# A change to a kernel

A Trainium2 kernel in raw Bass. Each change is traced through the code before it is run; then its result is given, and at the end why.

## The inputs

From the reference program:

~~~python
D_MODEL = 1024
BATCH = 1
SEQ = 256
DEPTH = 2
CHUNK = 64
Q_BLOCK = 128
N_BRANCHES = 3
BRANCH_WIDTH = 512
SB_HEADS = 8
SB_HEAD_DIM = BRANCH_WIDTH // SB_HEADS
CONV_CHANNELS = BRANCH_WIDTH
CONV_WIDTH = 31
GLA_HEADS = 4
GLA_KEY_DIM = BRANCH_WIDTH // 2
GLA_VALUE_DIM = BRANCH_WIDTH
GLA_HEAD_K = GLA_KEY_DIM // GLA_HEADS
GLA_HEAD_V = GLA_VALUE_DIM // GLA_HEADS
GLA_GATE_RANK = 16
GLA_GATE_TAU = 16.0
D_FF = 2816
NORM_EPS = 1e-6
IN_WIDTHS = (
    BRANCH_WIDTH, BRANCH_WIDTH, BRANCH_WIDTH,
    2 * CONV_CHANNELS,
    GLA_KEY_DIM, GLA_KEY_DIM, GLA_VALUE_DIM,
    GLA_VALUE_DIM,
    GLA_GATE_RANK,
    N_BRANCHES * D_MODEL,
)
IN_WIDTH = sum(IN_WIDTHS)
MEM_LEN = 256
HEAD_DIM = 64
LRU_WIDTH = 256
LRU_BLOCKS = 4
LRU_BLOCK = LRU_WIDTH // LRU_BLOCKS
CONV_WIDTH_2 = 4
LRU_C = 8.0
FOX_HEADS = 8
FOX_WIDTH = FOX_HEADS * HEAD_DIM
RET_HEADS = 4
RET_WIDTH = RET_HEADS * HEAD_DIM
MIX_WIDTH = LRU_WIDTH + FOX_WIDTH + RET_WIDTH
IN_WIDTH_2 = sum(SPLIT_SIZES)
def setup_inputs(seed=0):
    out = dict(first_inputs(seed))
    for name, value in second_inputs(seed + 1).items():
        if name != "x":
            out[name + "_2"] = value
    return out
def setup_inputs(seed=0):
    import zlib
    import numpy as np
    out = dict(_drawn_inputs(seed))
    spreads = {}
    factors = {'conv_ln_b': 2.773,
     'gla_b_alpha': 7.75,
     'post_mix_g_2': 4.241,
     'conv_b_2': 3.51,
     'b_rg_2': 8.0,
     'b_ig_2': 8.0,
     'pre_cross_g_2': 4.788,
     'post_cross_g_2': 4.456,
     'mem_norm_g_2': 2.884,
     'pre_ffn_g_2': 3.739,
     'post_ffn_g_2': 5.347}
    for name, (base, spread) in spreads.items():
        noise = np.random.default_rng([zlib.crc32(name.encode()), seed]).standard_normal(out[name].shape)
        drawn = base * np.exp(spread * noise) if base else spread * noise
        out[name] = __import__('jax').numpy.asarray(drawn.astype(out[name].dtype))
    for name, factor in factors.items():
        out[name] = (out[name] * factor).astype(out[name].dtype)
    return out
~~~

## The kernel

This version passes the check below. Parts that the changes do not touch are left out, as marked.

~~~python
from contextlib import ExitStack
import numpy as np
import concourse.bass as bass
from concourse import mybir
F32 = mybir.dt.float32
F32R = mybir.dt.float32r
I32 = mybir.dt.int32
U16 = mybir.dt.uint16
ALU = mybir.AluOpType
ACT = mybir.ActivationFunctionType
AX = mybir.AxisListType
P = 128
DEPTH = 2
T = 256
TT = T // P
D = 1024
# ... lines 17 to 25 left out
BW = 512
# ... lines 27 to 29 left out
TAU = 16.0
CW2 = 4
PAD2 = CW2 - 1
# ... lines 33 to 77 left out
PACK_A = {"conv_w": (0, 4 * CW), "conv_b": (124, 4), "ln_g": (128, 4), "ln_b": (132, 4), "gla_g": (136, 4),
# ... lines 79 to 83 left out
class Signals:
# ... lines 85 to 87 left out
    def _sem(self, stage):
        if stage not in self.sems:
            self.sems[stage] = self.make(stage)
        return self.sems[stage]
    def done(self, stage, step):
        steps = self.seen.setdefault((stage, self.layer), [])
        assert step not in steps, (stage, step)
        steps.append(step)
        return self._sem(stage), 1
    def after(self, stage, step, layer):
        if not self.counted:
            return self._sem(stage), layer + 1
        steps = self.counted[stage, layer]
        return self._sem(stage), sum(len(self.counted.get((stage, m), ())) for m in range(layer)) + steps.index(step) + 1
# ... lines 102 to 104 left out
def _program(ctx, nc, d, out, counted):
    def sb(name, shape, dt=F32):
        return ctx.enter_context(nc.sbuf_tensor(name, shape, dt))
    def sem(name):
        return ctx.enter_context(nc.semaphore(name))
    S = Signals(sem, counted)
    done, after = S.done, S.after
# ... lines 112 to 130 left out
    scratch = sb("scratch", [P, SCRATCH])
# ... lines 132 to 142 left out
    ss_in, std_in, rstd_in = column(TT), column(TT), column(TT)
# ... lines 144 to 179 left out
    halves = halves_f.bitcast(U16).rearrange("p (t b n) -> p t b n", t=TT, b=2)
    halves_T = halves_T_f.bitcast(U16).rearrange("p (t m n) -> p t m n", t=TT, m=4)
    joined = joined_f.rearrange("p (i t) -> p i t", i=2)
    planes = lambda w: w.bitcast(U16).rearrange("p (t b n) -> p t b n", t=TT, b=2)
    planes_T = lambda w: w.bitcast(U16).rearrange("p (t m n) -> p t m n", t=TT, n=P)
    conv_planes, conv_planes_T = planes(merged_f[:, 0:1024]), planes_T(merged_f[:, 1024:2048])
    sg_tail = sg[:, 1, :, :].rearrange("p t n -> p (t n)")
    gq_planes, gq_planes_T = planes(sg_tail[:, 0:512]), planes_T(sg_tail[:, 512:1024])
    sb_planes, sb_planes_T = planes(sg_tail), planes_T(pairbuf)
# ... lines 189 to 195 left out
    rstd_half, rstd_eighth = column(TT), column(TT)
# ... lines 197 to 200 left out
    fq = fqk_f[:, 0:1024].rearrange("p (t n) -> p t n", t=TT)
    fk = fqk_f[:, 1024:2048].rearrange("p (t n) -> p t n", t=TT)
    rqk = fq
    rope = fk
    ret_s = fqk_f.rearrange("p (h n) -> p h n", h=4)
    fqkT_f = b_mem(2048)
    fqT = fqkT_f[:, 0:1024].rearrange("p (c t) -> p c t", c=4)
    fkT = fqkT_f[:, 1024:2048].rearrange("p (c t) -> p c t", c=4)
    kmT = fqkT_f.rearrange("p (c m) -> p c m", c=KD)
    fvrT_f = b_mem(2048)
# ... lines 211 to 216 stand in the diff
    fl_f = b_mem(1024)
    fl = fl_f.rearrange("p (h s) -> p h s", h=4)
    fpT_f = b_mem(1024)
    fpT = fpT_f.rearrange("p (b t) -> p b t", b=8)
    vm = b_mem(2048).rearrange("p (m n) -> p m n", m=TT)
    lxT = b_mem(2 * (T + PAD2)).rearrange("p (c t) -> p c t", c=2)
    lyT = b_mem(512)
# ... lines 224 to 231 left out
    lxy = pairbuf.rearrange("p (t n) -> p t n", t=TT)
# ... lines 233 to 245 left out
    raw_landed = [sem(f"raw_landed{i}") for i in range(RAW_RING)]
    high_ready, low_ready, unit_done = sem("high_ready"), sem("low_ready"), sem("unit_done")
    gains_loaded, post_loaded, pack_loaded = sem("gains_loaded"), sem("post_gain_loaded"), sem("pack_loaded")
    ident_loaded, x_loaded = sem("ident_loaded"), [sem(f"x_loaded{t}") for t in range(TT)]
    x_ready, sq_in, std_ready, rstd_ready = sem("x_ready"), sem("sq_in"), sem("std_ready"), sem("rstd_ready")
    x_turned, hT_hi_ready, hT_ready = sem("x_turned"), sem("hT_hi_ready"), sem("hT_ready")
    gains_turned, gains_ready = sem("gains_turned"), sem("gains_ready")
    sq_out, sq_bias, std_out_ready, rstd_out_ready = sem("sq_out"), sem("sq_bias"), sem("std_out"), sem("rstd_out")
    weighted = sem("out_weighted")
# ... lines 255 to 260 stand in the diff
    pe_free = sem("pe_free")
    class Layer:
        def __init__(self, block, l):
            self.l = l
# ... lines 265 to 283 left out
    def mixed(L, k, stage):
        return lambda t, h: ((unit_done, L.unit(k)) if not h else
                             (unit_done, L.unit(k) + 1) if t else after(stage, "t0", L.l))
# ... lines 287 to 295 left out
        S.layer = L.l
# ... lines 297 to 301 left out
    def _(sp):
        def unit(L, k, halves):
            u = L.unit(k)
            if u == 1:
                sp.wait_ge(x_loaded[0], 16)
            if u >= RAW_RING:
                sp.wait_ge(unit_done, u - RAW_RING + 1)
            for dst, src in halves:
                sp.dma_start(dst, src).then_inc(raw_landed[u % RAW_RING], 16)
        def rows(w, l, k0, n, c0, width):
            return w[bass.ds(l, 1), k0:k0 + n * P, c0:c0 + width].rearrange("o (k p) n -> p (o k) n", p=P)
        def square(L, k, w, k0, c0):
            dst = raw[:, L.unit(k) % RAW_RING, :].rearrange("p (k n) -> p k n", k=4)
            unit(L, k, [(dst[:, 2 * i:2 * i + 2, :], rows(w, L.l, k0 + 2 * P * i, 2, c0, 512)) for i in range(2)])
# ... lines 316 to 329 left out
        def turn_halves(L, n, c):
            sp.wait_ge(halves_ready, L.turns(n, c))
            for t in range(TT):
                sp.dma_start_transpose(halves_T[:, t, :, :], halves[:, t, :, :].rearrange("p b n -> p (b n)")).then_inc(
                    halves_turned, 16)
        def ffn(L, n, k0, wg, wu, wd, ffn_ahead=None):
# ... lines 336 to 357 left out
        def turn_planes(out, src, turned):
            for t in range(TT):
                sp.dma_start_transpose(out[:, t, :, :], src[:, t, :, :].rearrange("p b n -> p (b n)")).then_inc(turned, 16)
        for l in range(DEPTH):
# ... lines 362 to 364 left out
            for n, c0 in enumerate(A_CHUNKS.values()):
                for kh in range(2):
# ... lines 367 to 372 left out
                    if k == U_FFN + 10:
                        sp.wait_ge(*after("conv_glu", "planes", l))
                        turn_planes(conv_planes_T, conv_planes, conv_turned)
                    if k == U_FFN + 13:
                        sp.wait_ge(*after("gla_decay", "planes", l))
                        turn_planes(gq_planes_T, gq_planes, gla_q_turned)
            for b in A_SECTIONS:
                for half in range(2):
                    for kh in range(2):
                        square(L, k, d["w_in"], 512 * kh, A_GATES + b * D + 512 * half)
                        k += 1
                        if k == U_FFN + 18:
                            sp.wait_ge(*after("sb_planes", "q", l))
                            turn_planes(sb_planes_T, sb_planes, sb_turned)
                        if k == U_FFN + 20:
                            sp.wait_ge(*after("sb_planes", "k", l))
                            turn_planes(sb_planes_T, sb_planes, sb_turned)
# ... lines 390 to 398 left out
        for l in range(DEPTH):
            L = enter(Layer("B", l))
            k = 0
            for n, c0 in enumerate(B_CHUNKS.values()):
# ... lines 403 to 408 stand in the diff
                        k += 1
            for name in ("w_cv_2", "w_ck_2"):
                for half in range(2):
                    for kh in range(2):
# ... lines 413 to 422 left out
        for t in range(TT):
            for h in range(2):
                sp.wait_ge(x_ready, 4 * (6 * DEPTH - 1) + 2 * t + h + 1)
                sp.dma_start(out[0, t * P:(t + 1) * P, 512 * h:512 * h + 512],
                             x[:, t, 512 * h:512 * h + 512]).then_inc(stored, 16)
        sp.wait_ge(stored, 16 * 2 * TT)
    @block.tensor
    def _(pe):
# ... lines 431 to 433 left out
        def products(left, tiles, parts, bank, start, stop, before=None, halves=1, mark=None, before_low=None,
                     rows=range(TT)):
            hi, lo = left
            passes = ((hi, 0), (hi, 1), (lo, 0))
            steps = [(i, n) for i in range(len(tiles)) for n in range(3)]
            if before_low:
                steps = [(i, n) for i in range(len(tiles)) for n in (0, 1)] + [(i, 2) for i in range(len(tiles))]
            for t in rows:
                for half in range(halves):
                    for i, n in steps:
# ... lines 444 to 451 left out
                        mm = nc.tensor.matmul(bank(t, half), act[:, tiles[i], t * P:(t + 1) * P], w,
                                              start=start and (i, n) == steps[0], stop=stop and (i, n) == steps[-1])
# ... lines 454 to 465 left out
        def square(L, k, left, first, bank, start, stop, before=None, mark=None):
# ... lines 467 to 469 left out
        def first_pair(L, j, k, second, banks, bank_free=lambda t: None):
# ... lines 471 to 505 left out
        def rows_lead(L, j, before=lambda t, i: None):
            def step(t, i):
# ... lines 508 to 514 left out
        def turn(src, banks, blocks=4):
            for c in range(blocks):
                for t in range(TT):
                    at = (c % 2) * T + t * P
                    mm = nc.tensor.transpose(ps[:, banks + c // 2, at:at + P], src[:, t, c * P:(c + 1) * P], ident)
            return mm
# ... lines 521 to 583 left out
        def gla_updates(l):
# ... lines 585 to 588 left out
            for half in range(2):
                rows = slice(64 * half, 64 * half + 64)
# ... lines 591 to 599 left out
        def gla_reads(l):
            pe.wait_ge(*after("gla_state", "last", l))
            pe.sem_inc(pe_free, 1)
            for e in range(2):
                rows = slice(64 * e, 64 * e + 64)
# ... lines 605 to 611 left out
        def gla_turn(l):
            pe.wait_ge(*after("gla_out", "gated", l))
            turn(go_f.rearrange("p (t n) -> p t n", t=TT), 6).then_inc(*done("gla_out_turned", "turned"))
        def sb_logits(l, c):
            pe.wait_ge(*after("sb_planes", "kT", l))
            if c:
                pe.wait_ge(*after("sb_keep", f"copied{c - 1}", l))
            else:
                pe.wait_ge(*after("gla_out", "rows", l))
# ... lines 621 to 655 left out
        def conv_rows(l):
# ... lines 657 to 661 left out
            mm.then_inc(*done("conv_rows", "rows"))
        def conv_normed(l):
            pe.wait_ge(*after("conv_norm", "normed1", l))
            pe.wait_ge(*after("sb_keep", "exponent3", l))
            turn(conv_n, 4).then_inc(*done("conv_normed", "turned"))
# ... lines 667 to 675 left out
        def mixer_a(L):
            l, k = L.l, U_FFN
            evicted = list(A_CHUNKS)
            steps = {("conv_g", 1): [gla_alpha], ("gla_v", 0): [gla_decays], ("gla_r", 0): [gla_updates],
# ... lines 680 to 698 left out
            for i, b in enumerate(A_SECTIONS):
                for half in range(2):
                    if i:
                        pe.wait_ge(*after("merge", f"branch{i - 1}_{half}", l))
                    else:
                        pe.wait_ge(*after("sb_in", "v" if half else "k", l))
# ... lines 705 to 752 left out
        def fox_forget(l):
            pe.wait_ge(*after("fox_gate", "copied", l))
# ... lines 755 to 758 left out
            mm.then_inc(*done("fox_forget", "turned"))
        def fox_decay(l):
            pe.wait_ge(*after("fox_gate", "log", l))
# ... lines 762 to 764 left out
            pe.wait_ge(*after("fox_gate", "wide", l))
            at_rows = [flog_wide[:, t, :, :].rearrange("p r h -> p (r h)") for t in range(TT)]
            nc.tensor.matmul(ps[:, 7, 128:256], at_rows[0], konst("tri_le"), start=True, stop=True)
# ... lines 768 to 786 stand in the diff
            elif g == 2:
                pe.wait_ge(*after("ret_scores", "scores1", l))
            else:
                pe.wait_ge(*after("fox_rows", "rows2", l))
            bank = lambda i, e: ps[:, 6 + e, i * T:i * T + n]
            for i in range(2):
                c = 2 * (g % 2) + i
                for e in range(2):
                    rows, h = slice(64 * e, 64 * e + 64), 2 * c + e
                    nc.tensor.matmul(bank(i, e), fox_pick[rows, h:h + 1].broadcast_to([64, P]), fox_parts[rows, 0:n],
                                     start=True, stop=False)
                for e in range(2):
                    rows = slice(64 * e, 64 * e + 64)
                    mm = nc.tensor.matmul(bank(i, e), fqT[rows, c, t * P:(t + 1) * P], fkT[rows, c, 0:n],
                                          start=False, stop=True)
            mm.then_inc(*done("fox_logits", f"logits{g}"))
# ... lines 803 to 820 left out
        def fox_out(l, g):
            pe.wait_ge(*after("fox_p", f"copied{g}", l))
            pe.wait_ge(*after("fox_in", "v", l))
# ... lines 824 to 830 left out
        def ret_turn(l):
            pe.wait_ge(*after("ret_rope", "rotated", l))
            pe.wait_ge(*after("fox_rows", "rows1", l))
            turn(rope, 6).then_inc(*done("ret_turned", "qk"))
# ... lines 835 to 845 left out
        def ret_rows(l):
# ... lines 847 to 857 left out
            mm.then_inc(*done("ret_rows", "rows"))
        def ret_back(l):
            pe.wait_ge(*after("ret_norm", "gated", l))
            turn(ry_f.rearrange("p (t n) -> p t n", t=TT), 6, 2).then_inc(*done("ret_back", "turned"))
        def turned_square(L, k, left, first, bank, start, stop):
# ... lines 863 to 865 left out
            for i in range(4):
                for c in range(4):
                    out_ = ps[:, bank + c // 2, (c % 2) * T:(c % 2 + 1) * T]
                    for n, (act, part) in enumerate(((hi, 0), (lo, 0), (hi, 1))):
                        mm = nc.tensor.matmul(out_, parts[part][:, i, c * P:(c + 1) * P], act[:, first + i, :],
                                              start=start and (i, n) == (0, 0) and c % 2 == 0,
                                              stop=stop and (i, n) == (3, 2) and c % 2 == 1)
            mm.then_inc(unit_done, 1)
        def mixer_b(L):
            l = L.l
            k = 0
# ... lines 877 to 884 stand in the diff
                if n == 1:
                    banks_free(L, 0, 1)
                elif n:
                    pe.wait_ge(*after(*read[n - 2], l))
# ... lines 889 to 893 left out
                for kh in range(2):
# ... lines 895 to 897 left out
                    for step in steps.get((n, kh), ()):
                        step(l)
            memory_steps = [[lambda: fox_out(l, 0), lambda: ret_scores(l, 0)], [lambda: fox_turn_p(l, 1), lambda: ret_scores(l, 1)],
                            [lambda: fox_out(l, 1), lambda: fox_logits(l, 2)], [lambda: fox_logits(l, 3)],
                            [lambda: fox_turn_p(l, 2)], [lambda: fox_out(l, 2), lambda: ret_rows(l)],
                            [lambda: fox_turn_p(l, 3)], [lambda: fox_out(l, 3), lambda: ret_back(l)]]
            for n in range(4):
                pe.wait_ge(*after(*read[4 + n], l))
                for kh in range(2):
# ... lines 907 to 911 left out
                    for step in memory_steps[2 * n + kh]:
                        step()
# ... lines 914 to 927 left out
        def cross(L):
# ... lines 929 to 936 left out
            for half in range(2):
# ... lines 938 to 942 left out
                turn(cq[:, :, half * 512:half * 512 + 512], 4 + 2 * half).then_inc(*done("cross_turned", f"q{half}"))
            def logits(g):
                t, half = g % 2, g // 2
                pe.wait_ge(*after("cross_in", f"qT{half}", l))
# ... lines 947 to 1008 left out
    def _(act):
# ... lines 1010 to 1023 left out
        def norm_in(L, j):
# ... lines 1025 to 1029 left out
            for t in range(TT):
                act.wait_ge(sq_in, L.sub(j, 2, t + 1))
                nc.scalar.activation(std_in[:, t:t + 1], ss_in[:, t:t + 1], ACT.Sqrt, bias=EPS,
                                     scale=1.0 / D).then_inc(std_ready, 1)
# ... lines 1034 to 1037 left out
        def turned(L, j, t, kh):
            act.wait_ge(x_turned, L.sub(j, 4, 2 * t + kh + 1))
            for c in range(4):
                nc.scalar.activation(hT_hi[:, 4 * kh + c, t * P:(t + 1) * P], ps[:, 6 - 2 * t + kh, c * P:(c + 1) * P],
                                     ACT.Copy, scale=pre_gain(L, j, 4 * kh + c)).then_inc(hT_hi_ready, 1)
# ... lines 1043 to 1046 left out
        def norm_out(L, j, last, complete, half):
# ... lines 1048 to 1054 left out
            def root_mean(t):
                act.wait_ge(sq_out, L.sub(j, 4, 2 * t + 2))
                act.wait_ge(sq_bias, L.sub(j, 2, t + 1))
                nc.scalar.activation(std_out[:, t:t + 1], ss_out[:, 2 * t + 1:2 * t + 2], ACT.Sqrt,
                                     bias=bias_out[:, t:t + 1], scale=m / D).then_inc(std_out_ready, 1)
# ... lines 1060 to 1074 left out
        def ffn(L, n, j, k0):
            f = L.ffn(n)
            def silu(M, k, c, bank=6):
                multiplied(M, k)
                for t in range(TT):
                    silu_t = nc.scalar.activation(sil[:, t, :], ps[:, bank + t, 0:FC], ACT.Silu, scale=rstd_in[:, t:t + 1])
# ... lines 1081 to 1117 left out
            hidden(c, hT_hi[:, 2:4, :])
            root(L, j)
            high(L, end + AHEAD)
            norm_out(L, j, end, ffn_outputs(L, n, end), not L.b)
# ... lines 1122 to 1128 stand in the diff
        def chunk_rows(n):
            return ps[:, 2 * (n % 2):2 * (n % 2) + 2, :]
        def two(bank):
            return ps[:, bank:bank + 2, :].rearrange("p b (c t) -> p (b c) t", c=2)
        def gla_alpha(l):
# ... lines 1134 to 1136 left out
            nc.scalar.activation(gdec, gdec, ACT.Exp, scale=-1.0).then_inc(*done("gla_soft", "exp"))
            act.wait_ge(*after("gla_soft", "exp", l))
            nc.scalar.activation(gdec, gdec, ACT.Ln, bias=1.0).then_inc(*done("gla_soft", "ln"))
        def gla_decays(l):
            act.wait_ge(*after("gla_sums", "sums", l))
            nc.scalar.activation(gdec, ps[:, 4, :], ACT.Exp, scale=-1.0 / TAU).then_inc(*done("gla_exp", "to_end"))
            nc.scalar.activation(lam.rearrange("p c n -> p (c n)"), ps[:, 5, 0:8], ACT.Exp,
                                 scale=-1.0 / TAU).then_inc(*done("gla_exp", "chunk"))
        def gla_std(l):
            act.wait_ge(*after("gla_out", "rows", l))
# ... lines 1147 to 1151 left out
            nc.scalar.activation(stdg, ssg, ACT.Sqrt, bias=EPS, scale=1.0 / P).then_inc(*done("gla_std", "std"))
        def gla_out(l):
            act.wait_ge(*after("gla_out_turned", "turned", l))
            for c in range(4):
                nc.scalar.activation(bT_hi[:, c, :], two(6)[:, c, :], ACT.Copy,
                                     scale=packed(PACK_A, "gla_g")[:, c:c + 1]).then_inc(*done("gla_out_high", f"out{c}"))
        def sb_weights(l, c):
# ... lines 1159 to 1165 left out
            nc.scalar.activation(sb_e, sb_e, ACT.Exp, scale=-1.0).then_inc(*done("sb_weights", f"exp{c}"))
# ... lines 1167 to 1175 left out
        def conv_std(l):
# ... lines 1177 to 1180 left out
            for t in range(TT):
                act.wait_ge(*after("conv_std", f"sum{t}", l))
                nc.scalar.activation(cstd[:, t:t + 1], css[:, t:t + 1], ACT.Sqrt, bias=EPS,
                                     scale=1.0 / BW).then_inc(*done("conv_std", f"std{t}"))
        def conv_out(l):
            act.wait_ge(*after("conv_normed", "turned", l))
            for c in range(4):
                nc.scalar.activation(conv_y[:, c, :], two(4)[:, c, :], ACT.Silu, bias=packed(PACK_A, "ln_b")[:, c:c + 1],
                                     scale=packed(PACK_A, "ln_g")[:, c:c + 1]).then_inc(*done("conv_out", f"act{c}"))
# ... lines 1190 to 1193 left out
        def merged_high(l, kh):
            for t in range(TT):
                act.wait_ge(*after("merged_turned", f"k{kh}t{t}", l))
                nc.scalar.activation(hT_hi[:, 4 * kh:4 * kh + 4, t * P:(t + 1) * P],
                                     ps[:, 4 + 2 * kh + t, :].rearrange("p (c n) -> p c n", c=4),
                                     ACT.Copy, scale=0.5).then_inc(*done("merged_high", f"k{kh}t{t}"))
        def mixer_a(L):
# ... lines 1201 to 1205 left out
            for n, name in enumerate(A_CHUNKS):
# ... lines 1207 to 1216 left out
                if name == "conv_a":
                    act.wait_ge(*after("tanh_scale", "eighth", l))
# ... lines 1219 to 1228 left out
                dst, stage, step, func = plan[name]
                if name == "sb_q":
                    act.wait_ge(*after("conv_glu", "planes", l))
# ... lines 1232 to 1277 left out
        def memory_std(l):
# ... lines 1279 to 1284 left out
            for t in range(TT):
                act.wait_ge(*after("memory_std", f"sum{t}", l))
                nc.scalar.activation(std_mem[:, t:t + 1], ss_mem[:, t:t + 1], ACT.Sqrt, bias=EPS,
                                     scale=1.0 / D).then_inc(*done("memory_std", f"std{t}"))
# ... lines 1289 to 1299 left out
        def fox_soft(l):
            act.wait_ge(*after("fox_gate", "logits", l))
# ... lines 1302 to 1304 left out
            nc.scalar.activation(ftmp, ftmp, ACT.Exp, scale=-1.0).then_inc(*done("fox_soft", "exp"))
            act.wait_ge(*after("fox_soft", "exp", l))
            nc.scalar.activation(ftmp, ftmp, ACT.Ln, bias=1.0).then_inc(*done("fox_soft", "ln"))
        def lru_lambda(l):
# ... lines 1309 to 1311 left out
            nc.scalar.activation(lru_t, lru_t, ACT.Exp, scale=-1.0).then_inc(*done("lru_act", "lambda"))
# ... lines 1313 to 1318 left out
        def lru_decay(l):
            act.wait_ge(*after("lru_math", "log1", l))
            nc.scalar.activation(lru[3], lru[1], ACT.Tanh).then_inc(*done("lru_act", "tanh"))
            act.wait_ge(*after("lru_act", "tanh", l))
            nc.scalar.activation(lru[1], lru[1], ACT.Exp).then_inc(*done("lru_act", "decay"))
            act.wait_ge(*after("lru_turn", "y", l))
            nc.scalar.activation(lyT, lyT, ACT.Gelu_apprx_tanh).then_inc(*done("lru_act", "gelu"))
# ... lines 1326 to 1350 left out
        def ret_std(l):
            act.wait_ge(*after("ret_norm", "sums", l))
            nc.scalar.activation(rstat2, rstat, ACT.Sqrt, bias=EPS, scale=1.0 / 64).then_inc(*done("ret_std", "std"))
        def ret_out(l):
            act.wait_ge(*after("ret_back", "turned", l))
            nc.scalar.activation(hT_hi[:, 6:8, :], ps[:, 6, :].rearrange("p (c t) -> p c t", c=2),
                                 ACT.Copy).then_inc(*done("ret_out_high", "out"))
        def mixer_b(L):
# ... lines 1359 to 1366 stand in the diff
            for n in range(6):
                if n == 5:
                    lru_gates(l)
                if n != 1:
# ... lines 1371 to 1374 left out
                        "o p n -> p (o n)")).then_inc(pack_loaded, 16)
                    rms_ready(L, 0)
                elif n in between:
                    between[n]()
# ... lines 1379 to 1384 stand in the diff
                    between[n]()
                if n == 5:
                    rows(rg, chunk_rows(n)[:, :, 256:512], "ret_in", "g", ACT.Silu)
                k += 2
            steps = [lambda: (fox_p(l, 0), fox_exp(l, 1)),
# ... lines 1390 to 1396 left out
            for n in range(4):
                for kh in range(2):
                    high(L, k + kh + AHEAD)
                    steps[2 * n + kh]()
                multiplied(L, k + 1)
                if n < 2:
                    copy(vm[:, :, n * 512:n * 512 + 512], chunk_rows(n), "memory_in", f"v{n}")
                else:
                    copy(kmT[:, 4 * (n - 2):4 * (n - 2) + 4, :], two(2 * (n % 2)), "memory_keys", f"k{n - 2}")
# ... lines 1406 to 1415 left out
        def cross(L):
# ... lines 1417 to 1427 left out
            def q(t, first, last, step):
                cols = slice(512 * first, 512 * last)
                copy(cq[:, t, cols].rearrange("p (h n) -> p h n", n=512), ps[:, 2 * t + first:2 * t + last, :], "cross_in",
                     step, rstd_in[:, t:t + 1])
# ... lines 1432 to 1438 left out
            def weights(g):
                act.wait_ge(*after("cross_p_turned", f"turned{g}", l))
                copy(cpT[g], ps[:, 4 + g, :], "cross_p", f"copied{g}")
# ... lines 1442 to 1502 left out
    def _(dve):
        V = nc.vector
# ... lines 1505 to 1508 left out
        def weight_low(L, k):
            u = L.unit(k)
            if u >= UNITS:
                return
            dve.wait_ge(high_ready, u + 1)
            if u in NARROW:
                src, hi, lo = narrow_parts(u)
            else:
                src, hi, lo = raw[:, u % RAW_RING, :], w_hi[:, u % HIGH_RING, :], w_lo[:, u % RAW_RING, :]
            V.tensor_tensor(lo, src, flat(hi), ALU.subtract).then_inc(low_ready, 1)
        def norm_in(L, j):
            for t in range(TT):
                dve.wait_ge(std_ready, L.sub(j, 2, t + 1))
                V.reciprocal(rstd_in[:, t:t + 1], std_in[:, t:t + 1]).then_inc(rstd_ready, 1)
# ... lines 1523 to 1531 left out
        def norm_out(L, j, last, half):
# ... lines 1533 to 1541 left out
            def scale(t):
# ... lines 1543 to 1574 left out
        def ffn(L, n, j, k0):
# ... lines 1576 to 1585 left out
            def part(c):
                dve.wait_ge(hid_ready, f * NCHUNK + (c + 1))
                V.tensor_copy(halves, pairbuf[:, 512:1024].bitcast(U16).rearrange("p (t n b) -> p t b n", t=TT, b=2)).then_inc(
# ... lines 1589 to 1642 left out
        def two(bank):
            return ps[:, bank:bank + 2, :].rearrange("p b (c t) -> p (b c) t", c=2)
# ... lines 1645 to 1660 left out
        def part_planes(dst, src):
            return V.tensor_copy(dst, src.bitcast(U16).rearrange("p t (n b) -> p t b n", b=2))
        def join_planes(dst, src):
            for t in range(TT):
                joint = V.tensor_copy(dst.bitcast(U16).rearrange("p c (n b) -> p b c n", b=2)[:, :, :, t * P:(t + 1) * P],
                                      src[:, t, :, :].rearrange("p (b c) n -> p b c n", b=2))
            return joint
# ... lines 1668 to 1676 left out
        def gla_keys(l):
            dve.wait_ge(gla_q_turned, l * 32 + 32)
            join_planes(gqT, gq_planes_T).then_inc(*done("gla_decay", "q"))
# ... lines 1680 to 1683 left out
        def gla_states(l):
            dve.wait_ge(*after("gla_updates", "updates", l))
            dve.wait_ge(*after("gla_exp", "chunk", l))
            for n in range(4):
                for c in range(2):
                    t, half = n // 2, n % 2
                    update = ps[:, 6 + half, (2 * c + t) * P:(2 * c + t + 1) * P]
                    step = "last" if (n, c) == (3, 1) else f"n{n}c{c}"
                    if n == 0:
                        V.tensor_copy(gstate[:, c, n, :], update).then_inc(*done("gla_state", step))
                    else:
                        dve.wait_ge(*after("gla_state", f"n{n - 1}c{c}", l))
                        V.scalar_tensor_tensor(gstate[:, c, n, :], gstate[:, c, n - 1, :], lam[:, c, n:n + 1], update,
                                               ALU.mult, ALU.add).then_inc(*done("gla_state", step))
        def gla_rows(l):
            dve.wait_ge(*after("gla_reads", "reads", l))
            o = go_f.rearrange("p (t c e v) -> p t c e v", t=TT, c=2, e=2)
            for e in range(2):
                V.tensor_scalar(o[:, :, :, e, :], ps[:, 4 + e, :].rearrange("p (t c v) -> p t c v", t=TT, c=2), 0.125, None,
                                ALU.mult).then_inc(*done("gla_out", "rows" if e else "rows_even"))
            dve.wait_ge(*after("gla_out", "rows", l))
# ... lines 1705 to 1718 left out
        def conv_glu(l):
# ... lines 1720 to 1722 left out
            part_planes(conv_planes, conv_u).then_inc(*done("conv_glu", "planes"))
        def conv_in(l):
            dve.wait_ge(conv_turned, l * 32 + 32)
            join_planes(uT[:, :, CPAD:CPAD + T], conv_planes_T).then_inc(*done("conv_glu", "u"))
# ... lines 1727 to 1739 left out
        def conv_centre(l):
            dve.wait_ge(*after("conv_rows", "rows", l))
# ... lines 1742 to 1776 left out
        def merge(L, k, i, half):
# ... lines 1778 to 1780 left out
            out_, rows = merged[:, :, half * 512:half * 512 + 512], sg[:, half, :, :]
            if i == 0:
                V.scalar_tensor_tensor(out_, rows, 1.0, ps[:, 2 * half:2 * half + 2, :], ALU.add, ALU.mult).then_inc(*done("merge", f"branch{i}_{half}"))
                return
            V.scalar_tensor_tensor(rows, rows, 1.0, ps[:, 2 * half:2 * half + 2, :], ALU.add, ALU.mult).then_inc(*done("merge", f"gated{i}_{half}"))
            dve.wait_ge(*after("merge", f"gated{i}_{half}", l))
            V.tensor_tensor(out_, out_, rows, ALU.add).then_inc(*done("merge", f"branch{i}_{half}"))
# ... lines 1788 to 1793 left out
        def mixer_a(L):
# ... lines 1795 to 1801 left out
            V.tensor_scalar(rstd_half, rstd_in, 0.5, None, ALU.mult).then_inc(*done("tanh_scale", "half"))
            V.tensor_scalar(rstd_eighth, rstd_in, 0.125, None, ALU.mult).then_inc(*done("tanh_scale", "eighth"))
# ... lines 1804 to 1889 left out
        def rope_angles():
# ... lines 1891 to 1897 left out
            for name, table, quarter in (("sin", sin, 0.0), ("cos", cos, 0.25)):
                ROUND = 1.5 * 2 ** 23
                steps = [
# ... lines 1901 to 1908 left out
                for n, step in enumerate(steps):
                    label = name if n == len(steps) - 1 else f"{name}{n}"
                    step().then_inc(*done("rope_angles", label))
                    dve.wait_ge(*after("rope_angles", label, 0))
        def fox_gate(L):
            l = L.l
            multiplied(L, 2)
            V.tensor_copy(fcT[0:16, :], ps[0:16, 6, 0:T]).then_inc(*done("fox_gate", "copied"))
            V.memset(flog_wide, 0.0).then_inc(*done("fox_gate", "cleared"))
            V.tensor_copy(fox_pick, konst("fox_pick")).then_inc(*done("fox_gate", "pick"))
            weight_low(L, 5)
            dve.wait_ge(*after("fox_forget", "turned", l))
            dve.wait_ge(pack_loaded, l * 16 + (48 * DEPTH + 16))
            for t in range(TT):
# ... lines 1923 to 1928 stand in the diff
            dve.wait_ge(*after("fox_gate", "log", l))
            dve.wait_ge(*after("fox_gate", "cleared", l))
            V.tensor_copy(flog_wide[:, :, :, 0:8], flog.unsqueeze(2).broadcast_to([P, TT, 4, 8])).then_inc(
                *done("fox_gate", "wide"))
        def fox_sums(l):
            dve.wait_ge(*after("fox_decay", "sums", l))
            V.tensor_copy(fcum.rearrange("p t h -> p (t h)"), ps[:, 7, 0:16]).then_inc(*done("fox_gate", "sums"))
            V.tensor_copy(fox_parts, ps[:, 7, 128:384]).then_inc(*done("fox_gate", "high"))
            dve.wait_ge(*after("fox_gate", "high", l))
            for r, step in ((32, "rows32"), (96, "rows")):
                V.tensor_tensor(fox_parts[r:r + 8, :], ps[r:r + 8, 7, 128:384], flat(fox_parts[r:r + 8, :]),
                                ALU.subtract).then_inc(*done("fox_gate", step))
        def lru_lambda(l):
            e, s, s2, acc = lru_t, lru_c, stat[:, 100:102], stat[:, 102:104]
            def then(ins, step):
                ins.then_inc(*done("lru_lambda", step))
                dve.wait_ge(*after("lru_lambda", step, l))
            then(V.tensor_scalar(lsp, packed(PACK_B, "lam"), -1.0, 0.0, ALU.mult, ALU.max), "max")
            dve.wait_ge(*after("lru_act", "lambda", l))
            then(V.tensor_scalar(s, e, 2.0, None, ALU.add), "two")
# ... lines 1949 to 1951 left out
            then(V.tensor_scalar(acc, s2, 1.0 / 17, 1.0 / 15, ALU.mult, ALU.add), "term15")
            for n in range(13, 0, -2):
                then(V.tensor_tensor(acc, acc, s2, ALU.mult), f"times{n}")
                then(V.tensor_scalar(acc, acc, 1.0 / n, None, ALU.add), f"term{n}")
# ... lines 1956 to 1965 stand in the diff
                for c in range(2):
                    src, dst = lxT[:, c, i:i + T], lru[0][:, c * T:(c + 1) * T]
                    if i == 0:
# ... lines 1969 to 1988 left out
        def lru_scan(l):
# ... lines 1990 to 1998 left out
            V.tensor_tensor(lru[0], lru[3], lyT, ALU.mult).then_inc(*done("lru_math", "out"))
# ... lines 2000 to 2003 left out
        def fox_rows(l, g):
            t, n = g // 2, P * (g // 2 + 1)
            dve.wait_ge(*after("fox_logits", f"logits{g}", l))
            if g:
                dve.wait_ge(*after("fox_p_turned", f"turned{g - 1}", l))
            for i in range(2):
                for e in range(2):
                    b, h = 2 * i + e, 2 * (2 * (g % 2) + i) + e
                    src, decay = ps[:, 6 + e, i * T:i * T + n], fcum[:, t, h:h + 1]
                    label = f"rows{g}" if b == 3 else f"rows{g}_{b}"
# ... lines 2014 to 2018 left out
            dve.wait_ge(*after("fox_rows", f"rows{g}", l))
# ... lines 2020 to 2054 left out
        def ret_turned(l):
            dve.wait_ge(*after("ret_turned", "qk", l))
            V.tensor_copy(rT, two(6)).then_inc(*done("ret_rope", "qkT"))
# ... lines 2058 to 2064 left out
        def ret_norm(l):
            dve.wait_ge(*after("ret_rows", "rows", l))
# ... lines 2067 to 2088 left out
            V.tensor_tensor(hT_lo[:, 6:8, :], ps[:, 6, :].rearrange("p (c t) -> p c t", c=2), flat(hT_hi[:, 6:8, :]),
                            ALU.subtract).then_inc(*done("ret_out_low", "out"))
        def mixer_b(L):
            l = L.l
# ... lines 2093 to 2106 stand in the diff
            ret_rope(l)
            fox_rows(l, 1)
            weight_low(L, 14)
            lru_log(l)
# ... lines 2111 to 2265 left out
~~~

## The check

Each version is built for the chip and then run in the instruction-level simulator with its race detector on. The run must end, and the outputs must be finite and agree with the reference within bounds. A version can fail by a data race, a semaphore race, a deadlock, NaN or inf, wrong values, a read of memory that it has not written, or a refusal by the build. The simulator fills memory that was never written with NaN and refuses most reads of bytes that still belong to an earlier tile.

## Change 1, to the kernel above

~~~diff
--- before.py
+++ after.py
@@ -211,6 +211,7 @@
     fv_f, rT_f = fvrT_f[:, 0:1024], fvrT_f[:, 1024:2048]
     fv = fv_f.rearrange("p (t n) -> p t n", t=TT)
     rT = rT_f.rearrange("p (c t) -> p c t", c=4)
+    fox_planes, fox_planes_T = planes(fv_f), planes_T(rT_f)
     rv_f, rg_f = b_mem(512), b_mem(512)
     rv = rv_f.rearrange("p (t n) -> p t n", t=TT)
     rg = rg_f.rearrange("p (t n) -> p t n", t=TT)
@@ -255,6 +256,7 @@
     ffn_out, root_loaded, const_loaded = sem("ffn_out"), sem("root_loaded"), sem("const_loaded")
     silu_ready, hid_ready = sem("silu_ready"), sem("hid_ready")
     halves_ready, halves_turned, hid_joined = sem("halves_ready"), sem("halves_turned"), sem("hid_joined")
+    fox_turned = sem("fox_rows_turned")
     conv_turned, gla_q_turned, sb_turned = sem("conv_u_turned"), sem("gla_q_turned"), sem("sb_qk_turned")
     gT_hi_ready, gT_ready = sem("gT_hi_ready"), sem("gT_ready")
     stored, memory_loaded = sem("stored"), sem("memory_loaded")
@@ -403,6 +405,17 @@
                 for kh in range(2):
                     square(L, k, d["w_in_2"], 512 * kh, c0)
                     k += 1
+                    if k == 9:
+                        sp.wait_ge(*after("fox_planes", "q", l))
+                        turn_planes(fox_planes_T, fox_planes, fox_turned)
+                    if k == 11:
+                        sp.wait_ge(*after("fox_planes", "k", l))
+                        sp.wait_ge(*after("fox_planes", "qT", l))
+                        turn_planes(fox_planes_T, fox_planes, fox_turned)
+                    if k == 12:
+                        sp.wait_ge(*after("fox_planes", "xy", l))
+                        sp.wait_ge(*after("fox_planes", "kT", l))
+                        turn_planes(fox_planes_T, fox_planes, fox_turned)
                     if (n, kh) == (0, 1):
                         turn_halves(*((Layer("B", l - 1), 0) if l else (Layer("A", DEPTH - 1), 1)), NCHUNK - 1)
                         narrow(L, k, d["w_in_2"], B_FF, 8)
@@ -768,19 +781,10 @@
             nc.tensor.matmul(ps[:, 7, 256:384], at_rows[0], konst("ones"), start=True, stop=False)
             mm = nc.tensor.matmul(ps[:, 7, 256:384], at_rows[1], konst("tri_le"), start=False, stop=True)
             mm.then_inc(*done("fox_decay", "sums"))
-        def fox_turn(l, which):
-            pe.wait_ge(*after("fox_in", which, l))
-            if which == "k":
-                pe.wait_ge(*after("fox_gate", "rows", l))
-            turn(fq if which == "q" else fk, 4 if which == "q" else 6).then_inc(*done("fox_turned", which))
-        def lru_turn(l):
-            pe.wait_ge(*after("lru_in", "xy", l))
-            pe.wait_ge(*after("fox_in", "qT", l))
-            turn(lxy, 4).then_inc(*done("lru_turned", "xy"))
         def fox_logits(l, g):
             t, n = g // 2, P * (g // 2 + 1)
             if g == 0:
-                pe.wait_ge(*after("fox_in", "kT", l))
+                pe.wait_ge(*after("fox_planes", "kT", l))
                 pe.wait_ge(*after("fox_gate", "rows", l))
             elif g == 1:
                 pe.wait_ge(*after("fox_rows", "rows0", l))
@@ -877,8 +881,7 @@
             chunks = [("fox_q", 512), ("fox_k", 0), ("lru_xy", 0), ("fox_v", 0), ("ret_qk", 0), ("ret_vg", 0)]
             read = [("fox_in", "q"), ("fox_in", "k"), ("lru_in", "xy"), ("fox_in", "v"), ("ret_in", "qk"),
                     ("ret_in", "g"), ("memory_in", "v0"), ("memory_in", "v1")]
-            steps = {(1, 0): [fox_forget], (1, 1): [fox_decay, lambda l: fox_turn(l, "q")],
-                     (2, 1): [lambda l: fox_turn(l, "k")], (3, 1): [lru_turn, lambda l: fox_logits(l, 0)],
+            steps = {(1, 0): [fox_forget], (1, 1): [fox_decay], (3, 1): [lambda l: fox_logits(l, 0)],
                      (4, 1): [lru_gates, lambda l: fox_logits(l, 1)], (5, 0): [lambda l: fox_turn_p(l, 0)],
                      (5, 1): [ret_turn]}
             for n in range(len(chunks)):
@@ -1122,7 +1125,7 @@
         def copy(dst, src, stage, step, scale=1.0, func=ACT.Copy):
             nc.scalar.activation(dst, src, func, scale=scale).then_inc(*done(stage, step))
         def rows(dst, src, stage, step, func=ACT.Copy):
-            scale = rstd_half if func == ACT.Tanh or step == "a" else rstd_eighth if (stage, step) == ("sb_in", "q") else rstd_in
+            scale = rstd_half if func == ACT.Tanh or step == "a" else rstd_eighth if step == "q" else rstd_in
             for t in range(TT):
                 last = nc.scalar.activation(dst[:, t, :], src[:, t, :], func, scale=scale[:, t:t + 1])
             last.then_inc(*done(stage, step))
@@ -1359,8 +1362,6 @@
             l = L.l
             k = 1
             between = {0: lambda: (fox_soft(l), lru_lambda(l)),
-                       2: lambda: (act.wait_ge(*after("fox_turned", "q", l)), copy(fqT, two(4), "fox_in", "qT", 64 ** -0.5)),
-                       3: lambda: (act.wait_ge(*after("fox_turned", "k", l)), copy(fkT, two(6), "fox_in", "kT")),
                        4: lambda: fox_exp(l, 0)}
             evicted = [(fq, "fox_in", "q"), (fk, "fox_in", "k"), (lxy, "lru_in", "xy"), (fv, "fox_in", "v"),
                        (rqk, "ret_in", "qk"), (rv, "ret_in", "v")]
@@ -1379,6 +1380,12 @@
                 high(L, k + 1 + AHEAD)
                 multiplied(L, k + 1 if n else k)
                 dst, stage, step = evicted[n]
+                if n == 0:
+                    act.wait_ge(*after("fox_planes", "eighth", l))
+                if n == 3:
+                    act.wait_ge(fox_turned, l * 96 + 96)
+                if n == 4:
+                    act.wait_ge(*after("fox_planes", "q", l))
                 rows(dst, chunk_rows(n) if n < 5 else chunk_rows(n)[:, :, 0:256], stage, step)
                 if n == 0:
                     high(L, k + 2 + AHEAD)
@@ -1923,6 +1930,7 @@
                 V.scalar_tensor_tensor(flog[:, t, :], ps[:, 6, T + t * 8:T + t * 8 + 8], rstd_in[:, t:t + 1], packed(PACK_B, "fox_b"),
                                        ALU.mult, ALU.add).then_inc(*done("fox_gate", "logits" if t else "logits0"))
             weight_low(L, 6)
+            fox_part(l, "q")
             dve.wait_ge(*after("fox_soft", "ln", l))
             z = flog.rearrange("p t h -> p (t h)")
             V.scalar_tensor_tensor(z, z, 0.0, ftmp, ALU.min, ALU.subtract).then_inc(*done("fox_gate", "log"))
@@ -1956,10 +1964,24 @@
             then(V.tensor_tensor(acc, acc, s, ALU.mult), "half")
             then(V.scalar_tensor_tensor(lsp, acc, 2.0, lsp, ALU.mult, ALU.add), "softplus")
             then(V.tensor_scalar(lsp, lsp, -LRU_C, None, ALU.mult), "scaled")
+        def fox_part(l, which):
+            dve.wait_ge(*after("lru_in" if which == "xy" else "fox_in", which, l))
+            if which == "k":
+                dve.wait_ge(fox_turned, l * 96 + 32)
+            if which == "xy":
+                dve.wait_ge(fox_turned, l * 96 + 64)
+            part_planes(fox_planes, {"q": fq, "k": fk, "xy": lxy}[which]).then_inc(*done("fox_planes", which))
+        def fox_join(l, which):
+            dve.wait_ge(fox_turned, l * 96 + (32 if which == "q" else 64))
+            join_planes(fqT if which == "q" else fkT, fox_planes_T).then_inc(*done("fox_planes", which + "T"))
         def lru_conv(l):
-            dve.wait_ge(*after("lru_turned", "xy", l))
-            V.tensor_copy(lxT[:, :, PAD2:PAD2 + T], two(4)[:, 0:2, :]).then_inc(*done("lru_turn", "x"))
-            V.tensor_copy(lyT.rearrange("p (c t) -> p c t", c=2), two(4)[:, 2:4, :]).then_inc(*done("lru_turn", "y"))
+            dve.wait_ge(fox_turned, l * 96 + 96)
+            halves_of = lambda c: fox_planes_T.rearrange("p t (b m) n -> p t b m n", b=2)[:, :, :, c:c + 2, :]
+            for name, out_, c in (("x", lxT[:, :, PAD2:PAD2 + T], 0), ("y", lyT.rearrange("p (c t) -> p c t", c=2), 2)):
+                whole = out_.bitcast(U16).rearrange("p c (n b) -> p b c n", b=2)
+                for t in range(TT):
+                    joint = V.tensor_copy(whole[:, :, :, t * P:(t + 1) * P], halves_of(c)[:, t, :, :, :])
+                joint.then_inc(*done("lru_turn", name))
             dve.wait_ge(*after("lru_turn", "x", l))
             w = packed(PACK_B, "conv_w").rearrange("p (c w) -> p c w", c=2)
             for i in range(CW2):
@@ -2093,14 +2115,21 @@
             V.memset(lxT[:, :, 0:PAD2], 0.0).then_inc(*done("lru_turn", "pad"))
             weight_low(L, 4)
             norm_in(L, 0)
+            V.tensor_scalar(rstd_eighth, rstd_in, 0.125, None, ALU.mult).then_inc(*done("fox_planes", "eighth"))
             fox_gate(L)
             weight_low(L, 7)
+            fox_join(l, "q")
             fox_sums(l)
+            fox_part(l, "k")
             weight_low(L, 8)
             lru_lambda(l)
-            for k in (9, 10, 11, 12):
-                weight_low(L, k)
+            weight_low(L, 9)
+            fox_part(l, "xy")
+            fox_join(l, "k")
+            weight_low(L, 10)
+            weight_low(L, 11)
             lru_conv(l)
+            weight_low(L, 12)
             fox_rows(l, 0)
             weight_low(L, 13)
             fox_weights(l, 0)
~~~

### Trace

1. The hunks in order.
 - `fox_planes`/`fox_planes_T` are U16 views of `fv_f` and `rT_f`.
 - New semaphore `fox_turned`.
 - SP issues three `turn_planes` pairs at k = 9, 11, 12.
 - PE loses `fox_turn` and `lru_turn` (banks 4 to 7). `fox_logits` 0 now waits `fox_planes` `kT`.
 - ACT `rows` scales every step `"q"` by `rstd_eighth`. The copies into `fqT` and `fkT` go.
 - ACT gains waits at n = 0, 3, 4.
 - DVE gains `fox_part`, `fox_join`, a rewritten `lru_conv` and a write of `rstd_eighth`. `weight_low` 12 moves after `lru_conv`.

2. Shapes. `fv_f` holds 1024 fp32, or 2048 U16 = t2·b2·n512. `rT_f` gives t2·m8·n128. Each transpose takes [128, 1024] 2-byte elements to [128, 8, 128]. Partition count and dtype fit the Trainium skill's DMA page (2-byte, multiple of 16, SBUF destination, issued from SP), and every new transpose is on SP, so no second transposing stream appears. `join_planes` splits m = 8 into b2·c4 and fills `fqT` [128, 4, 256]. In `lru_conv`, `halves_of(0)` takes m 0:2 for x and `halves_of(2)` takes 2:4 for y. Source and destination are both [p, 2, 2, 128]. x is columns 0:256 of `lxy`, y is 256:512, matching the old `two(4)[:, 0:2]` and `[:, 2:4]`.

3. Values. The old `fqT` copy multiplied by 64 ** -0.5 = 0.125; now `rows` uses `rstd_eighth` for `fox_in` `q`. Could another `rows` call carry step `"q"`? The visible cross path uses `copy` with `rstd_in`. GLA applies 0.125 in `gla_rows`; its plan entry is left out, so nothing printed shows a second `"q"`.

4. `fox_turned` counts. Each pair gives 2 × 16 = 32, so a layer adds 96. Layer 0 thresholds are 32, 64, 96; layer 1's are 128, 160, 192. Can pair 2's increments satisfy the wait for 32? SP issues pair 2 only after `fox_planes` `k` and `qT`, and both follow a DVE wait for 32. Pair 3 follows `xy` and `kT`, both behind 64. Layer 1's first pair follows the new layer's `q`, long after `lru_conv` took 96. Each threshold needs the full count of all issued transfers, as the Trainium skill's DMA page requires. No mixed increment remains.

5. Reuse of the planes. `k` overwrites `fv_f` after 32, when pair 1 has finished reading it; `xy` overwrites after 64. Pair 2 overwrites `rT_f` after `qT`, pair 3 after `kT`. ACT writes the real `fv` at n = 3 after 96. `ret_turned` writes `rT` on DVE after `lru_conv` has waited 96. These accesses are ordered.

6. Sources. `fq` is overwritten as `rqk` at n = 4; the new wait for `fox_planes` `q` covers DVE's read. `fk` becomes `rope`, whose writer `ret_rope` stands later on DVE than the read in `fox_part` `k` and behind DVE's wait for 64, a count that pair 2 raises only after SP has waited for `k`. `lxy` waits on `lru_in` `xy`. Who last used these bytes at the start of B? In layer 1, layer 0's `fox_out` and `ret_scores` are earlier users, not the last: cross (`cpT`) and `norm_in` (`out_b`) use them again afterwards; for layer 0 the `b_mem` placement is left out.

7. PSUM. The removed turns carried waits. `fox_logits` 0 uses banks 6 and 7. DVE readers of bank 6 (`fcT`, logits) and bank 7 (`fox_sums`) end before `fox_gate` `rows`, still waited on. Banks 4 and 5 lose a user, adding no accessor.

8. SP index. n = 0 issues units 0, 1 and narrow 2, leaving k = 3. Then n1 ends at 5, n2 at 7, n3 at 9, n4 at 11, n5 at 13. So the turns come after units 8, 10 and 11.

9. Can SP at k = 9 stop its own producer? `q` planes need `fox_in` `q` (units 0, 1) and `weight_low` 6, with units up to 8 issued. The ACT wait for `eighth` needs only `norm_in` and `weight_low` 4, and `rows` needs `rstd_in` anyway. No cycle.

10. k = 11. DVE `qT` follows `weight_low` 7. `fox_sums` needs `fox_decay`, after unit 4, whose `wide` precedes the join. `k` planes need ACT's n = 1. Units up to 10 are out. Closed.

11. k = 12. `xy` follows `weight_low` 8 and 9 and needs unit 6. `kT` needs 64. PE can run to unit 8, then stands in `fox_logits` 0 for `kT`, which does not need unit 9's product. ACT at n = 3 waits 96 after its `high` calls; `xy` and `kT` come before `weight_low` 10 and 11 on DVE. `lru_gates` at (4, 1) waits for `lru_conv` after unit 10, whose low part precedes `lru_conv`. `weight_low` 12 is needed only by unit 12. With `AHEAD` = 3 the chain opens; the constant is left out.

12. `fox_planes` increments all come from DVE in the order eighth, q, qT, k, xy, kT, so `after` names counts 1 to 6 without ambiguity.

13. DVE's own dependencies. `V.tensor_scalar(rstd_eighth, rstd_in, ...)` comes right after `norm_in(L, 0)`, which writes `rstd_in` on the same engine with `rstd_ready`. The Trainium skill's VectorE page says program order does not make such a read safe without a semaphore, though an intervening DVE op removed the staleness measured. Is there a wait on `rstd_ready` between? The tail of `norm_in`, lines 1523 to 1531, is left out. `mixer_a` has the same multiply, also preceded by left-out lines. The printed text neither shows the wait nor rules it out, so this stays the open point.

14. Other DVE chains: `lru_conv` waits `lru_turn` `x` before the taps, and ACT's gelu waits `y`, incremented by the second copy, behind the first on a FIFO engine.

15. Weighing. Counts, reuse, banks and the blocking order all close. The riskiest transfer access is the `fv_f`/`rT_f` double use, closed by `act.wait_ge(fox_turned, l * 96 + 96)` and the 32/64 waits. The remaining doubt is the unsynchronised-looking `rstd_in` read, which would be a data race if the hidden tail has no wait. The forecast leans to a pass.

Verdict before the run: it passes the check (chance of passing: 62 in 100).

### Result

The version passed the check.

## Why change 1 passed

A near version failed with a data race:

~~~text
RaceCondition: Single-core race (core 0)
WRITE(scratch) without proper synchronization with prior op READ(scratch) which is DVE instruction #1157, but this WRITE is only synchronized with DVE instructions through #1156. The current op is SDMA packets on HWDGE queue of SP (qSPDynamicHW) engines 0,1,2,3,4,5,6,7,8,9,10,11,12,13,14,15 (#552 on engine 0).
Prior Instruction I-16385 : DVE TensorCopy wait:S[fox_rows_turned]>=64 out=[dt.uint16@scratch_set+12288:[[34400, 128], [1, 2], [512, 4], [2, 128]]] in=[dt.uint16@scratch_set+16384:[[34400, 128], [1, 1024]]] 
[cut]
~~~

From that version to this one:

~~~diff
--- before.py
+++ after.py
@@ -411,7 +411,9 @@
                     if k == 11:
                         sp.wait_ge(*after("fox_planes", "k", l))
+                        sp.wait_ge(*after("fox_planes", "qT", l))
                         turn_planes(fox_planes_T, fox_planes, fox_turned)
                     if k == 12:
                         sp.wait_ge(*after("fox_planes", "xy", l))
+                        sp.wait_ge(*after("fox_planes", "kT", l))
                         turn_planes(fox_planes_T, fox_planes, fox_turned)
                     if (n, kh) == (0, 1):
~~~

The tightest place is the shared view `fox_planes_T` over `rT_f`: pair 3 of the transposes overwrites it, so `fox_join(l, "k")` must first have finished reading pair 2's result.

DVE signals `fox_planes` in the order eighth, q, qT, k, xy, kT. In layer 0 these are counts 1 to 6. `fox_part(l, "xy")` precedes `fox_join(l, "k")`, so `after("fox_planes", "xy", l)` gives 5, which says nothing about the join. `sp.wait_ge(*after("fox_planes", "kT", l))` raises the threshold to 6.

The near version lacked that line. Its message names the pair. The unordered write is an SP-queue DMA. The prior read is a DVE TensorCopy waiting `S[fox_rows_turned]>=64`, the first copy of the layer 0 `kT` join. The DMA was synchronised only through #1156, and the read is #1157.

The other differing line, the `qT` wait, adds no ordering: count 4 for `k` already includes `qT` at 3.

The rule comes from the message and the code: a DMA that overwrites what DVE reads needs a wait covering the last DVE reader. DVE's own waits for 32 and 64 protect other orders: a DMA's reads before DVE rewrites `fv_f`, and a DMA's writes of `rT_f` before the joins read them. They do not hold back the next DMA's write until the join has read.

The trace in hindsight. The forecast was right. Steps 4 and 5 decided it: "pair 3 after `kT`". Step 12's counts are right, but it did not draw from them that xy at 5 leaves kT at 6 uncovered.

Step 3 is false: "nothing printed shows a second `"q"`". The removed `rows` line prints `("sb_in", "q")`, which took `rstd_eighth` before and still does.

Step 15 is false in "closed by" the 96 wait "and the 32/64 waits": the `rT_f` overwrite by pair 3 is closed by SP's `kT` wait.

Step 11 guessed `AHEAD` and left out the gate `u - RAW_RING + 1`; the pass shows no deadlock with the real constants. Steps 6 and 13 rested on left-out lines; the pass settles both for the simulator, while the chip was not run.

To carry over. When a DMA reuses a buffer that DVE reads, compute the count behind SP's wait and check that it includes the last reading instruction; a wait on a step signalled just before that read does not cover it.
